# A change to a kernel

A Trainium2 kernel in Tile. Each change is traced through the code before it is run; then its result is given, and at the end why.

## The inputs

From the reference program:

~~~python
D_MODEL = 1024
BATCH = 1
SEQ = 128
DEPTH = 2
DEC_BATCH = 1
DEC_SEQ = 512
PAST_LEN = 128
GRID_W = 64
N_HEADS = 8
N_KV_HEADS = 2
HEAD_DIM = 64
Q_W = N_HEADS * HEAD_DIM
KV_W = N_KV_HEADS * HEAD_DIM
AXIS_DIM = HEAD_DIM // 2
ROPE_THETA = 10000.0
Q_BLOCK = 128
CONV_W = 512
CONV_K = 31
POOL_W = 512
POOL_GROUPS = 4
POOL_GC = POOL_W // POOL_GROUPS
POOL_WINDOWS = (2, 4, 8, 16)
SGU_W = 512
SGU_GROUPS = 4
SGU_GC = SGU_W // SGU_GROUPS
SGU_CHUNK = 128
BRANCH_W = 512
N_BRANCH = 4
D_FF = 4 * D_MODEL
IN_W = Q_W + 2 * KV_W + 2 * CONV_W + POOL_W + 2 * SGU_W
EPS = 1e-6
kernel_name = "hybrid_diffusion_prefix_trunk_step"
_drawn_inputs = setup_inputs
def setup_inputs(seed: int = 0) -> dict:
    key = jax.random.key(seed)
    ks = jax.random.split(key, 32)
    f32 = jnp.float32
    def nrm(k, shape, scale):
        return jax.random.normal(k, shape, f32) * scale
    D = D_MODEL
    return {
        'x_prompt': nrm(ks[0], (BATCH, SEQ, D), 1.0),
        'x_sample': nrm(ks[1], (DEC_BATCH, DEC_SEQ, D), 1.0),
        'cache_k': nrm(ks[2], (DEC_BATCH, DEPTH, PAST_LEN, N_KV_HEADS, HEAD_DIM), 1.0),
        'cache_v': nrm(ks[3], (DEC_BATCH, DEPTH, PAST_LEN, N_KV_HEADS, HEAD_DIM), 1.0),
        'c': nrm(ks[4], (DEC_BATCH, D), 1.0),
        'c_ctx': nrm(ks[5], (D,), 1.0),
        'w_mod': nrm(ks[6], (DEPTH, D, 6 * D), 0.5 * D ** -0.5),
        'b_mod': nrm(ks[7], (DEPTH, 6 * D), 0.01),
        'norm1_g': 1.0 + nrm(ks[8], (DEPTH, D), 0.05),
        'w_in': nrm(ks[9], (DEPTH, D, IN_W), D ** -0.5),
        'q_norm_g': 1.0 + nrm(ks[10], (DEPTH, HEAD_DIM), 0.05),
        'k_norm_g': 1.0 + nrm(ks[11], (DEPTH, HEAD_DIM), 0.05),
        'conv_w': nrm(ks[12], (DEPTH, CONV_K, CONV_W), CONV_K ** -0.5),
        'conv_b': nrm(ks[13], (DEPTH, CONV_W), 0.01),
        'conv_ln_g': 1.0 + nrm(ks[14], (DEPTH, CONV_W), 0.05),
        'conv_ln_b': nrm(ks[15], (DEPTH, CONV_W), 0.01),
        'pool_w': nrm(ks[16], (DEPTH, POOL_GROUPS, POOL_GC, POOL_GC), POOL_GC ** -0.5),
        'pool_scale': 1.0 + nrm(ks[17], (DEPTH, POOL_W), 0.05),
        'sgu_norm_g': 1.0 + nrm(ks[18], (DEPTH, SGU_W), 0.05),
        'sgu_w': nrm(ks[19], (DEPTH, SGU_GROUPS, SGU_CHUNK, SGU_CHUNK), SGU_CHUNK ** -0.5),
        'sgu_b': 1.0 + nrm(ks[20], (DEPTH, SGU_GROUPS, SGU_CHUNK), 0.01),
        'w_branch': nrm(ks[21], (DEPTH, N_BRANCH, BRANCH_W, D), BRANCH_W ** -0.5),
        'w_gate': nrm(ks[22], (DEPTH, D, N_BRANCH * D), D ** -0.5),
        'b_gate': nrm(ks[23], (DEPTH, N_BRANCH * D), 0.01),
        'w_out': nrm(ks[24], (DEPTH, D, D), D ** -0.5),
        'norm2_g': 1.0 + nrm(ks[25], (DEPTH, D), 0.05),
        'w_mlp_in': nrm(ks[26], (DEPTH, D, D_FF), D ** -0.5),
        'w_mlp_out': nrm(ks[27], (DEPTH, D_FF, D), D_FF ** -0.5),
        'final_norm_g': 1.0 + nrm(ks[28], (D,), 0.05),
    }
def setup_inputs(seed=0):
    import zlib
    import numpy as np
    out = dict(_drawn_inputs(seed))
    spreads = {}
    factors = {'cache_k': 8.0,
     'cache_v': 8.0,
     'q_norm_g': 8.0,
     'conv_b': 8.0,
     'conv_ln_g': 7.008,
     'conv_ln_b': 8.0,
     'pool_scale': 5.563,
     'sgu_norm_g': 7.077,
     'sgu_b': 8.0,
     'b_gate': 8.0}
    for name, (base, spread) in spreads.items():
        noise = np.random.default_rng([zlib.crc32(name.encode()), seed]).standard_normal(out[name].shape)
        drawn = base * np.exp(spread * noise) if base else spread * noise
        out[name] = __import__('jax').numpy.asarray(drawn.astype(out[name].dtype))
    for name, factor in factors.items():
        out[name] = (out[name] * factor).astype(out[name].dtype)
    return out
~~~

## The kernel

This version passes the check below.

~~~python
from contextlib import ExitStack, contextmanager
import numpy as np
import concourse.bass as bass
import concourse.tile as tile
from concourse import mybir
from concourse._compat import with_exitstack
F32 = mybir.dt.float32
F32R = mybir.dt.float32r
AF = mybir.ActivationFunctionType
ALU = mybir.AluOpType
AX = mybir.AxisListType
P = 128
D = 1024
KC = D // P
DEPTH = 2
SEQ = 128
LAT = 512
T = SEQ + LAT
TH = T // 2
PAST = 128
NH, NKV, HD = 8, 2, 64
HE = HD // 2
CONV_W, CONV_K = 512, 31
PADC = CONV_K // 2
CB = PADC + SEQ + PADC + LAT + PADC
CO = SEQ + PADC + LAT
NG = 4
WINDOWS = (2, 4, 8, 16)
PP = 8
PB = PP + SEQ + PP + LAT + PP
DFF = 4096
EPS = 1e-6
GRID_W = 64
CONV_LATER = 6000
DMA_AHEAD = 4
FILL = 1.4
TCARGS = dict(schedule_with_timeline_sim=True)
SEGS = ((0, SEQ, 1), (SEQ, T, 0))
HALVES = ((0, TH), (TH, T))
P0 = 512 - TH
BR_ORDER = (0, 3, 2, 1)
def _order():
    r = [("q", i) for i in range(4)] + [("k", 0), ("v", 0)] + [("a", i) for i in range(8)]
    gate = lambda b: [("g", b, m) for m in range(8)]
    branch = lambda b: [("b", b, m) for m in range(4)]
    r += gate(0) + [("sv", i) for i in range(4)] + branch(0) + [("u", i) for i in range(4)]
    r += gate(3) + [("p", i) for i in range(4)] + branch(3)
    r += gate(2) + branch(2) + gate(1) + branch(1)
    r += [("o", m) for m in range(8)] + [("i", 0, j) for j in range(8)]
    for b in range(4):
        if b < 3:
            r += [("i", b + 1, j) for j in range(8)]
        r += [("f", b, m) for m in range(8)]
    return r
ORDER = _order()
NS = len(ORDER)
C_BMOD, C_N1, C_N2, C_BG = 0, 48, 56, 64
C_CW, C_CB, C_LG, C_LB, C_PS = 96, 220, 224, 228, 232
C_QE, C_QO, C_KG, C_KS, C_FG = 236, 237, 238, 239, 240
NC = 248
def _f(x):
    return x.bitcast(F32)
def _run(g):
    try:
        while True:
            next(g)
    except StopIteration as e:
        return e.value
def _weave(main, other, ratio):
    live, due = [main, other], 0.0
    while live:
        due += ratio
        while main in live and (due >= 1 or other not in live):
            due -= 1
            if next(main, StopIteration) is StopIteration:
                live.remove(main)
        if other in live and next(other, StopIteration) is StopIteration:
            live.remove(other)
@with_exitstack
def trunk(ctx, tc, a, o):
    nc = tc.nc
    vec, act, pool, pe, sp = nc.vector, nc.scalar, nc.gpsimd, nc.tensor, nc.sync
    uid = [0]
    def nm(s):
        uid[0] += 1
        return f"{s}{uid[0]}"
    def opened(name):
        return tc.tile_pool(name=name, bufs=1, reuse_waits="tile")
    cst = ctx.enter_context(tc.tile_pool(name="cst", bufs=1))
    wp = ctx.enter_context(tc.tile_pool(name="wp", bufs=1))
    hp = ctx.enter_context(tc.tile_pool(name="hp", bufs=1))
    sm = ctx.enter_context(tc.tile_pool(name="sm", bufs=1))
    ctx.enter_context(tc.manual_schedule(engines={mybir.EngineType.PE, mybir.EngineType.SP}))
    def maker(p, tag, bufs, width):
        def mk(n=width, dt=F32, base=tag):
            return p.tile([P, n], dt, tag=tag, bufs=bufs, padded_shape=[P, width], name=nm(base))
        return mk
    hslot = maker(hp, "h", 16, T)
    gx = maker(hp, "gx", 8, T)
    tmp = maker(hp, "tmp", 6, CB)
    acc = []
    @contextmanager
    def banks(**bufs):
        with tc.tile_pool(name=nm("acc"), bufs=1, space=bass.MemoryType.PSUM, reuse_waits="tile") as p:
            acc.append((p, bufs))
            yield
            acc.pop()
    def psum(tag):
        p, bufs = acc[-1]
        return p.tile([P, 512 if tag in ("pt", "po") else 1024], F32, tag=tag, bufs=bufs[tag], name=nm(tag))
    def small(n, dt=F32, bufs=16):
        return sm.tile([P, n], dt, tag=f"sm{n}", bufs=bufs, name=nm("sm"))
    def const(n, name, dt=F32):
        return cst.tile([P, n], dt, tag=name, name=name)
    @contextmanager
    def later(n):
        save = tc.cur_priority
        tc.cur_priority = save + n
        yield
        tc.cur_priority = save
    ident, ones_d, ones_c, ones_q, ones_k = (const(P, n) for n in ("ident", "ones_d", "ones_c", "ones_q", "ones_k"))
    pfix = const(NG * 32, "pfix")
    epsc = const(4, "epsc")
    cvec = const(2 * KC, "cvec")
    silu = const(KC * 32, "silu")
    modc = [const(96, f"mod{l}") for l in range(DEPTH)]
    lcol = [const(NC, f"cols{l}") for l in range(DEPTH)]
    bgh = const(32, "bgh")
    cw = const(4 * CONV_K, "cw")
    sp.dma_start(out=cvec, in_=a["cvec"])
    x = [gx(base="x") for _ in range(KC)]
    for c in range(KC):
        pool.dma_start(out=x[c], in_=a["x"][c])
    for l in range(DEPTH):
        pool.dma_start(out=lcol[l], in_=a["cols"][l])
    for t, n in ((ident, "ident"), (ones_q, "ones_q"), (ones_k, "ones_k"), (pfix, "pfix")):
        pool.dma_start(out=t, in_=a[n])
    for n, e in enumerate((EPS, HD * EPS)):
        vec.memset(epsc[:, n:n + 1], e)
    eps1, eps_q = (epsc[:, n:n + 1] for n in range(2))
    vec.memset(ones_d, 1.0 / D)
    vec.memset(ones_c, 1.0 / CONV_W)
    vec.memset(silu, 0.0)
    sv3 = silu.rearrange("p (k m) -> p k m", m=32)
    th, t2 = small(2 * KC), small(2 * KC)
    act.activation(th, cvec, AF.Tanh, scale=0.5)
    vec.scalar_tensor_tensor(t2, th, 1.0, cvec, ALU.add, ALU.mult)
    vec.tensor_scalar(sv3[:, :, 0:2], t2.rearrange("p (k s) -> p k s", s=2), 0.5, None, ALU.mult)
    qd = [tc.dram_tile([NH, 4, HE, T], F32, name=f"qd{l}") for l in range(DEPTH)]
    kd = [tc.dram_tile([2, P, T], F32, name=f"kd{l}") for l in range(DEPTH)]
    xd = tc.dram_tile([KC, P, T], F32, name="xd")
    order = [(l, s) for l in range(DEPTH) for s in range(NS)]
    nxt = {"dma": 0, "split": 0, "use": 0}
    raws, ready = {}, {}
    split_on = [vec]
    def raw_tile():
        return wp.tile([P, 1024], F32, tag="raw", bufs=3, name=nm("raw"))
    def split(src, mk, n, eng=None, mkl=None):
        h, lo = mk(n, F32R, "h"), (mkl or mk)(n, F32R, "l")
        act.activation(h, src, AF.Copy)
        (eng or vec).tensor_tensor(lo, src, _f(h), ALU.subtract)
        return h, lo
    wh_, wl_ = maker(wp, "wh", 3, 1024), maker(wp, "wl", 3, 1024)
    def advance(i):
        last = len(order) - 1
        while nxt["dma"] <= min(i + DMA_AHEAD, last):
            l, s = order[nxt["dma"]]
            r = raw_tile()
            sp.dma_start(out=r, in_=a["slabs"][l, s])
            raws[nxt["dma"]] = r
            nxt["dma"] += 1
        while nxt["split"] <= min(i + 2, last):
            n = nxt["split"]
            ready[n] = split(raws.pop(n), wh_, 1024, split_on[0], wl_)
            nxt["split"] += 1
    def use(*key):
        i = nxt["use"]
        assert ORDER[order[i][1]] == key, (key, ORDER[order[i][1]])
        nxt["use"] += 1
        advance(i)
        return tuple(w.rearrange("p (k c) -> p k c", c=P) for w in ready.pop(i))
    def step(v, w, kk, xk, first, last):
        (wh, wl), (xh, xl) = w, xk
        for pi, (w_, x_) in enumerate(((wh, xh), (wh, xl), (wl, xh))):
            for c0, c1 in HALVES:
                pe.matmul(v[:, c0:c1], w_[:, kk, :], x_[:, c0:c1], start=first and pi == 0, stop=last and pi == 2)
    def mtile(w, acts, k0=0):
        v = psum("ps")[:, P0:P0 + T]
        for k, xk in enumerate(acts):
            step(v, w, k0 + k, xk, k == 0, k == len(acts) - 1)
            yield
        return v
    def mtiles(keys, acts):
        vs = [psum(t)[:, P0:P0 + T] for t in ("ps", "ps", "sc")]
        ws = [use(*key) for key in keys]
        for k, xk in enumerate(acts):
            for v, w in zip(vs, ws):
                step(v, w, k, xk, k == 0, k == len(acts) - 1)
            yield
        return vs
    def mm3(dst, w, xk, first, last):
        (wh, wl), (xh, xl) = w, xk
        pe.matmul(dst, wh, xh, start=first, stop=False)
        pe.matmul(dst, wh, xl, start=False, stop=False)
        pe.matmul(dst, wl, xh, start=False, stop=last)
    def rstd_from(v, n, eps_t, eps, mk):
        r, u = mk(n, F32, "r"), mk(n, F32, "u")
        act.activation(r, v, AF.Abs_reciprocal_sqrt, bias=eps_t)
        vec.scalar_tensor_tensor(u, r, -0.5, r, ALU.mult, ALU.mult)
        vec.scalar_tensor_tensor(u, v, eps, u, ALU.add, ALU.mult)
        vec.scalar_tensor_tensor(r, u, 1.5, r, ALU.add, ALU.mult)
        return r
    def colsum(ones, src, n=T):
        hn = (n + 1) // 2
        v = psum("sc")[:, 512 - hn:512 - hn + n]
        for c0, c1 in ((0, hn), (hn, n)):
            pe.matmul(v[:, c0:c1], ones, src[:, c0:c1], start=True, stop=True)
        return v
    def sumsq(acc, xk, n, mk):
        q = mk(n, F32, "sq")
        act.activation(q, xk, AF.Square)
        if acc is None:
            return q
        vec.tensor_tensor(acc, acc, q, ALU.add)
        return acc
    def mod3(l, v):
        return modc[l].rearrange("p (v c s) -> p v c s", v=6, s=2)[:, v]
    def mod_steps(l, g):
        loads = [(k, j) for k in range(KC) for j in range(2)]
        got = {}
        def fetch(n):
            if n < len(loads):
                k, j = loads[n]
                got[n] = raw_tile()
                sp.dma_start(out=got[n], in_=a["w_mod"][l, k * P:(k + 1) * P, (2 * g + j) * D:(2 * g + j + 1) * D])
        fetch(0)
        yield
        t = psum("pt")
        for n, (k, j) in enumerate(loads):
            fetch(n + 1)
            r = got.pop(n)
            for hh in range(2):
                q = 2 * j + hh
                pe.matmul(t[32 * q:32 * q + 32], sv3[:, k, :], r[:, hh * 512:(hh + 1) * 512], start=k == 0, stop=k == KC - 1)
            yield
        rows = tmp(512)
        act.activation(rows, t, AF.Copy)
        yield
        tr = psum("pt")
        for nb in range(4):
            pe.transpose(tr[:, nb * P:(nb + 1) * P], rows[:, nb * P:(nb + 1) * P], ident)
        tv = tr.rearrange("p (n q m) -> p q n m", q=4, m=32)
        bm = lcol[l][:, C_BMOD:C_BMOD + 48].rearrange("p (v c) -> p v c", v=6)
        for q in range(4):
            v, c0 = 2 * g + q // 2, (q % 2) * 4
            vec.tensor_tensor(mod3(l, v)[:, c0:c0 + 4, :], tv[:, q, :, 0:2],
                              bm[:, v, c0:c0 + 4, None].to_broadcast([P, 4, 2]), ALU.add)
        yield
    side = []
    def tick():
        while side:
            if next(side[0], StopIteration) is not StopIteration:
                return
            side.pop(0)
    def flush():
        while side:
            tick()
    def scale_of(l, v, cg):
        s3 = small(2 * KC).rearrange("p (c s) -> p c s", s=2)
        vec.scalar_tensor_tensor(s3, mod3(l, v), 1.0, lcol[l][:, cg:cg + KC, None].to_broadcast([P, KC, 2]), ALU.add, ALU.mult)
        return s3
    def normed(ss, av, bv):
        r = rstd_from(colsum(ones_d, ss), T, eps1, EPS, tmp)
        out = []
        for c in range(KC):
            h0 = tmp(T)
            h, lo = hslot(T, F32R), hslot(T, F32R)
            for c0, c1, s in SEGS:
                vec.scalar_tensor_tensor(h0[:, c0:c1], x[c][:, c0:c1], av[:, c, s:s + 1], r[:, c0:c1], ALU.mult, ALU.mult)
            for c0, c1, s in SEGS:
                act.activation(h[:, c0:c1], h0[:, c0:c1], AF.Identity, bias=bv[:, c, s:s + 1])
            for c0, c1, s in SEGS:
                vec.scalar_tensor_tensor(lo[:, c0:c1], h0[:, c0:c1], bv[:, c, s:s + 1], _f(h)[:, c0:c1], ALU.add, ALU.subtract)
            out.append((h, lo))
        return out
    def qk(l, h, ap):
        lc = lcol[l]
        pt_ = maker(ap, "p", 6, T)
        rC, rS = gx(), gx()
        pool.dma_start(out=rC, in_=a["rope"][0])
        pool.dma_start(out=rS, in_=a["rope"][1])
        pr, sq = {}, {}
        def take_q(i, v):
            grp, e = divmod(i, 2)
            pr[i] = tmp(T)
            act.activation(pr[i], v, AF.Copy, scale=lc[:, (C_QE, C_QO)[e]:(C_QE, C_QO)[e] + 1])
            sq[grp] = sumsq(sq.get(grp), v, T, pt_)
        def rope_q(grp):
            r = rstd_from(colsum(ones_q, sq[grp]), T, eps_q, HD * EPS, pt_)
            cr, sr = gx(), gx()
            vec.tensor_tensor(cr, rC, r, ALU.mult)
            vec.tensor_tensor(sr, rS, r, ALU.mult)
            for e in range(2):
                m1, m2 = gx(), gx()
                vec.tensor_tensor(m1, pr[2 * grp], (cr, sr)[e], ALU.mult)
                vec.tensor_tensor(m2, pr[2 * grp + 1], (sr, cr)[e], ALU.mult)
                vec.tensor_tensor(m1, m1, m2, (ALU.subtract, ALU.add)[e])
                for part, y in enumerate(split(m1, pt_, T)):
                    pool.dma_start(out=qd[l][4 * grp:4 * grp + 4, 2 * part + e], in_=_f(y))
        for i, v in enumerate((yield from mtiles([("q", 0), ("q", 1), ("q", 2)], h))):
            take_q(i, v)
        v = yield from mtile(use("q", 3), h)
        take_q(3, v)
        rope_q(0)
        v = yield from mtile(use("k", 0), h)
        kp, kq = tmp(T), tmp(T)
        ss = sumsq(None, v, T, pt_)
        act.activation(kp, v, AF.Copy)
        rope_q(1)
        v = yield from mtile(use("v", 0), h)
        r = rstd_from(colsum(ones_k, ss), T, eps1, EPS, pt_)
        vec.tensor_tensor(kp, kp, r, ALU.mult)
        for b in range(2):
            pool.dma_start(out=kq[64 * b:64 * b + 64], in_=kp[64 - 64 * b:128 - 64 * b])
        vec.scalar_tensor_tensor(kp, kp, lc[:, C_KG:C_KG + 1], rC, ALU.mult, ALU.mult)
        pool.dma_start(out=o["nk"][l], in_=kp[:, 0:SEQ])
        vec.scalar_tensor_tensor(kq, kq, lc[:, C_KS:C_KS + 1], rS, ALU.mult, ALU.mult)
        vec.tensor_tensor(kp[0:64], kp[0:64], kq[0:64], ALU.subtract)
        vec.tensor_tensor(kp[64:128], kp[64:128], kq[64:128], ALU.add)
        for part, y in enumerate(split(kp, pt_, T)):
            pool.dma_start(out=kd[l][part], in_=_f(y))
        ks = [[ap.tile([P, T + PAST], F32R, tag="kk", bufs=4, name=nm("kk")) for _ in range(2)] for _ in range(NKV)]
        for kv in range(NKV):
            ck = tmp(PAST)
            pool.dma_start(out=ck, in_=a["ck"][l, kv])
            act.activation(ks[kv][0][:, T:], ck, AF.Copy)
            vec.tensor_tensor(ks[kv][1][:, T:], ck, _f(ks[kv][0])[:, T:], ALU.subtract)
            for part in range(2):
                src = kd[l][part].rearrange("(e v i) t -> v e i t", e=2, v=2)[kv]
                for rep in range(2):
                    pool.dma_start(out=_f(ks[kv][part])[64 * rep:64 * rep + 64, 0:T], in_=src)
        vf = tmp(T)
        act.activation(vf, v, AF.Copy)
        pool.dma_start(out=o["nv"][l], in_=vf[:, 0:SEQ])
        vt = ap.tile([P, 6 * 256], F32R, tag="vt", bufs=1, name=nm("vt"))
        v5, f5 = (z.rearrange("p (b v q d) -> p b v q d", b=6, v=2, q=2) for z in (vt, _f(vt)))
        cv = tmp(P)
        pool.dma_start(out=cv, in_=a["cv"][l])
        c3 = cv.rearrange("p (v d) -> p v d", v=2)
        for kv in range(NKV):
            act.activation(v5[:, 5, kv, 0, :], c3[:, kv, :], AF.Copy)
            vec.tensor_tensor(v5[:, 5, kv, 1, :], c3[:, kv, :], f5[:, 5, kv, 0, :], ALU.subtract)
        def v_rows():
            pt = psum("sc")
            for b in range(5):
                pe.transpose(pt[:, b * P:(b + 1) * P], vf[:, b * P:(b + 1) * P], ident)
            pv = pt[:, 0:T].rearrange("p (b v d) -> p b v d", b=5, v=2)
            for kv in range(NKV):
                act.activation(v5[:, 0:5, kv, 0, :], pv[:, :, kv, :], AF.Copy)
                vec.tensor_tensor(v5[:, 0:5, kv, 1, :], pv[:, :, kv, :], f5[:, 0:5, kv, 0, :], ALU.subtract)
        return ks, vt.rearrange("p (b v m) -> p b v m", b=6, v=2), v_rows
    def attention(l, ks, vt, ap, bo):
        pt_ = maker(ap, "p", 6, T)
        hmk, lmk = maker(ap, "pth", 3, 512), maker(ap, "ptl", 3, 512)
        qt_ = maker(ap, "q", 2, T)
        parts = {}
        def scores(hd, q):
            kh, kl = ks[hd // 4]
            out = parts.setdefault(hd, [])
            for qt in range(4):
                v = psum("sc")[:, P0:P0 + T]
                lq = q[:, SEQ + qt * P:SEQ + (qt + 1) * P]
                for pi, kk in enumerate((kh, kl)):
                    for c0, c1 in HALVES:
                        pe.matmul(v[:, c0:c1], lq, kk[:, SEQ + c0:SEQ + c1], start=pi == 0, stop=pi == 1)
                nmax, s_, p_ = small(1), small(1), pt_()
                vec.tensor_reduce(nmax, v, axis=AX.X, op=ALU.max, negate=True)
                act.activation(p_, v, AF.Exp, bias=nmax, accum_out=s_)
                vec.reciprocal(s_, s_)
                vec.tensor_scalar(p_, p_, s_, None, ALU.mult)
                out.append(p_)
                yield
        def values(hd, ps_):
            pp = []
            po = None
            for j in range(6):
                if j < 5:
                    pt = psum("pt")
                    for qt in range(4):
                        pe.transpose(pt[:, qt * P:(qt + 1) * P], ps_[qt][:, j * P:(j + 1) * P], ident)
                    pp.append(split(pt, hmk, 512, None, lmk))
                if j > 0:
                    if po is None:
                        po = psum("po")
                    for pi in range(2):
                        pe.matmul(po, vt[:, j, hd // 4, :], pp[j - 1][pi], start=j == 1 and pi == 0, stop=j == 5 and pi == 1)
                yield
            merge(po, 0, T - SEQ, hd, SEQ)
        def merge(po, b0, n, hd, c0):
            hf = slice(64 * (hd % 2), 64 * (hd % 2) + 64)
            t = tmp(512)
            act.activation(t[0:64, 0:n], po[64:128, b0:b0 + n], AF.Copy)
            s_ = tmp(512)
            vec.tensor_tensor(s_[hf, 0:n], po[0:64, b0:b0 + n], t[0:64, 0:n], ALU.add)
            bh, bl = bo[hd // 2]
            act.activation(bh[hf, c0:c0 + n], s_[hf, 0:n], AF.Copy)
            last[0] = vec.tensor_tensor(bl[hf, c0:c0 + n], s_[hf, 0:n], _f(bh)[hf, c0:c0 + n], ALU.subtract).ins
        def context(kv):
            kh, kl = ks[kv]
            q = qt_(512, F32R)
            pool.dma_start(out=_f(q).rearrange("p (h t) -> p h t", h=4),
                           in_=qd[l][4 * kv:4 * kv + 4].rearrange("h e i t -> (e i) h t")[:, :, 0:SEQ])
            v = psum("sc")[:, 0:512]
            for i in range(4):
                for pi, kk in enumerate((kh, kl)):
                    pe.matmul(v[:, i * P:(i + 1) * P], q[:, i * P:(i + 1) * P], kk[:, 0:SEQ], start=pi == 0, stop=pi == 1)
            yield
            v3 = v.rearrange("p (h t) -> p h t", h=4)
            nmax, s_, p_ = small(4), small(4), pt_(512)
            vec.tensor_reduce(nmax, v3, axis=AX.X, op=ALU.max, negate=True)
            for i in range(4):
                act.activation(p_[:, i * P:(i + 1) * P], v[:, i * P:(i + 1) * P], AF.Exp, bias=nmax[:, i:i + 1], accum_out=s_[:, i:i + 1])
            vec.reciprocal(s_, s_)
            p3 = p_.rearrange("p (h t) -> p h t", h=4)
            vec.tensor_tensor(p3, p3, s_[:, :, None].to_broadcast([P, 4, P]), ALU.mult)
            yield
            yield
            pt = psum("pt")
            for i in range(4):
                pe.transpose(pt[:, i * P:(i + 1) * P], p_[:, i * P:(i + 1) * P], ident)
            pp = split(pt, hmk, 512, None, lmk)
            yield
            yield
            po = psum("po")
            for pi in range(2):
                pe.matmul(po, vt[:, 0, kv, :], pp[pi], start=pi == 0, stop=pi == 1)
            for i in range(4):
                merge(po, i * P, P, 4 * kv + i, 0)
            yield
        def fetch(hd):
            q = qt_(T, F32R)
            pool.dma_start(out=_f(q), in_=qd[l][hd])
            return q
        def steps(g, n):
            for _ in range(n):
                try:
                    next(g)
                except StopIteration as e:
                    return e.value
                yield
        q = fetch(0)
        cur = scores(0, q)
        yield from steps(cur, 4)
        for hd in range(NH):
            done = parts[hd]
            if hd + 1 < NH:
                q = fetch(hd + 1)
                cur = scores(hd + 1, q)
                yield from steps(cur, 2)
            yield from values(hd, done)
            if hd + 1 < NH:
                yield from steps(cur, 2)
        yield from context(0)
        yield from context(1)
    def conv_in(l, c, h, cv):
        g = yield from mtile(use("a", 2 * c), h)
        t = tmp(T)
        act.activation(t, g, AF.Tanh, scale=0.5)
        v = yield from mtile(use("a", 2 * c + 1), h)
        b = cv(CB)
        for p0, p1 in ((0, PADC), (PADC + SEQ, 2 * PADC + SEQ), (CB - PADC, CB)):
            pool.memset(b[:, p0:p1], 0.0)
        for c0, c1, b0 in ((0, SEQ, PADC), (SEQ, T, 2 * PADC + SEQ)):
            vec.scalar_tensor_tensor(b[:, b0:b0 + c1 - c0], t[:, c0:c1], 1.0, v[:, c0:c1], ALU.add, ALU.mult)
        return b
    def conv_taps(l, c, b, cv):
        y = cv(CO)
        vec.tensor_scalar(y, b[:, 0:CO], cw[:, c * CONV_K:c * CONV_K + 1], lcol[l][:, C_CB + c:C_CB + c + 1], ALU.mult, ALU.add)
        for j in range(1, CONV_K):
            vec.scalar_tensor_tensor(y, b[:, j:j + CO], cw[:, c * CONV_K + j:c * CONV_K + j + 1], y, ALU.mult, ALU.add)
        return y
    def conv_out(l, ys, bo, mk):
        lc = lcol[l]
        s = mk(CO)
        vec.tensor_tensor(s, ys[0], ys[1], ALU.add)
        for y in ys[2:]:
            vec.tensor_tensor(s, s, y, ALU.add)
        yield
        m = colsum(ones_c, s, CO)
        ss = None
        for y in ys:
            vec.tensor_tensor(y, y, m, ALU.subtract)
            ss = sumsq(ss, y, CO, mk)
        yield
        r = rstd_from(colsum(ones_c, ss, CO), CO, eps1, EPS, mk)
        hg = small(2 * NG)
        vec.tensor_scalar(hg, lc[:, C_LG:C_LG + 2 * NG], 0.5, None, ALU.mult)
        for c, y in enumerate(ys):
            vec.tensor_tensor(y, y, r, ALU.mult)
            t = mk(CO)
            act.activation(t, y, AF.Tanh, scale=hg[:, c:c + 1], bias=hg[:, NG + c:NG + c + 1])
            vec.tensor_scalar(y, y, hg[:, c:c + 1], hg[:, NG + c:NG + c + 1], ALU.mult, ALU.add)
            z = mk(T)
            for c0, c1, b0 in ((0, SEQ, 0), (SEQ, T, SEQ + PADC)):
                n = c1 - c0
                vec.scalar_tensor_tensor(z[:, c0:c1], t[:, b0:b0 + n], 1.0, y[:, b0:b0 + n], ALU.add, ALU.mult)
            bo.append(split(z, bslot[0], T))
    def gelu2(v, n):
        q, t = tmp(n), tmp(n)
        act.activation(q, v, AF.Square)
        vec.tensor_scalar(q, q, 0.044715, 1.0, ALU.mult, ALU.add)
        vec.tensor_tensor(q, q, v, ALU.mult)
        act.activation(t, q, AF.Tanh, scale=float(np.sqrt(2.0 / np.pi)))
        vec.scalar_tensor_tensor(q, t, 1.0, v, ALU.add, ALU.mult)
        return q
    def sgu_v(l, h, mk):
        ac = [psum(t) for t in ("sc", "pt", "po", "ps")]
        dst = [ac[0][:, 0:512], ac[0][:, 512:1024], ac[1], ac[2], ac[3][:, 0:512]]
        gr, sb, wr = mk(512), mk(512), mk(512)
        for t, n in ((gr, "sgu_g"), (wr, "sgu_w"), (sb, "sgu_b")):
            pool.dma_start(out=t, in_=a[n][l])
        sw = split(wr, mk, 512)
        for s in range(4):
            wh, wl = (w.rearrange("p k c -> p (k c)") for w in use("sv", s))
            for b in range(5):
                for kk in range(2):
                    k = 2 * s + kk
                    hh, hl = (z[:, b * P:(b + 1) * P] for z in h[k])
                    ws = slice(kk * 512, (kk + 1) * 512)
                    for pi, (x_, w_) in enumerate(((hh, wh), (hh, wl), (hl, wh))):
                        pe.matmul(dst[b], x_, w_[:, ws], start=k == 0 and pi == 0, stop=k == KC - 1 and pi == 2)
                yield
        vs, s_ = [], small(5)
        for b in range(5):
            q = gelu2(dst[b], 512)
            g, t = mk(512), tmp(512)
            vec.tensor_copy(g, q)
            act.activation(t, q, AF.Square, accum_out=s_[:, b:b + 1])
            vs.append(g)
        vec.tensor_scalar(s_, s_, 1.0 / CONV_W, 4 * EPS, ALU.mult, ALU.add)
        r, u = small(5), small(5)
        act.activation(r, s_, AF.Abs_reciprocal_sqrt)
        vec.scalar_tensor_tensor(u, r, -0.5, r, ALU.mult, ALU.mult)
        vec.tensor_tensor(u, u, s_, ALU.mult)
        vec.scalar_tensor_tensor(r, u, 1.5, r, ALU.add, ALU.mult)
        vn = []
        for b in range(5):
            vec.scalar_tensor_tensor(vs[b], vs[b], r[:, b:b + 1], gr, ALU.mult, ALU.mult)
            vn.append(split(vs[b], mk, 512))
        return vn, sw, sb
    def sgu_out(g, vn, sw, sb, h):
        v = yield from mtile(use("u", g), h)
        us = gelu2(v, T)
        t = psum("sc")
        cs = slice(g * P, (g + 1) * P)
        for b in range(5):
            mm3(t[:, b * P:(b + 1) * P], tuple(z[:, cs] for z in vn[b]), tuple(z[:, cs] for z in sw), True, True)
        y = tmp(T)
        y3, t3 = (z.rearrange("p (b i) -> p b i", i=P) for z in (y, t[:, 0:T]))
        vec.tensor_tensor(y3, t3, sb[:, None, cs].to_broadcast([P, 5, P]), ALU.add)
        vec.scalar_tensor_tensor(y, y, 0.5, us, ALU.mult, ALU.mult)
        return split(y, bslot[0], T)
    def pool_in(g, h, mk):
        v = yield from mtile(use("p", g), h)
        b = tmp(PB)
        for p0, p1 in ((0, PP), (PP + SEQ, 2 * PP + SEQ), (PB - PP, PB)):
            pool.memset(b[:, p0:p1], 0.0)
        parts = ((0, SEQ, PP), (SEQ, T, 2 * PP + SEQ))
        for c0, c1, b0 in parts:
            act.activation(b[:, b0:b0 + c1 - c0], v[:, c0:c1], AF.Copy)
        w = WINDOWS[g]
        cur, n, st = b, PB, 1
        bufs = [tmp(PB), tmp(PB)]
        while st < w:
            n -= st
            nx = bufs[0]
            pool.tensor_tensor(nx[:, 0:n], cur[:, 0:n], cur[:, st:st + n], ALU.add)
            cur, st = nx, 2 * st
            bufs.reverse()
        off = PP - w // 2
        fx = pfix[:, g * 32:(g + 1) * 32]
        for f0, b0 in ((0, 0), (8, SEQ - 8), (16, SEQ + PP), (24, SEQ + PP + LAT - 8)):
            pool.tensor_tensor(cur[:, off + b0:off + b0 + 8], cur[:, off + b0:off + b0 + 8], fx[:, f0:f0 + 8], ALU.mult)
        z = tmp(T)
        for c0, c1, b0 in parts:
            o0 = b0 - PP + off
            vec.scalar_tensor_tensor(z[:, c0:c1], cur[:, o0:o0 + c1 - c0], 1.0 / w, b[:, b0:b0 + c1 - c0], ALU.mult, ALU.subtract)
        return split(z, mk, T)
    def pool_out(l, zs, pw):
        out = []
        for g in range(NG):
            v = yield from mtile([w.rearrange("p (g d) -> p g d", g=NG) for w in pw], [zs[g]], k0=g)
            h, lo = bslot[0](T, F32R), bslot[0](T, F32R)
            sc = lcol[l][:, C_PS + g:C_PS + g + 1]
            act.activation(h, v, AF.Copy, scale=sc)
            vec.scalar_tensor_tensor(lo, v, sc, _f(h), ALU.mult, ALU.subtract)
            out.append((h, lo))
        return out
    def gate(bi, m, h, gs):
        v = yield from mtile(use("g", bi, m), h)
        g = gx()
        act.activation(g, v, AF.Tanh, scale=0.5, bias=bgh[:, bi * 8 + m:bi * 8 + m + 1])
        gs.append(g)
    def branch(bi, gs, br, merged, mg):
        for mp in range(4):
            w = use("b", bi, mp)
            for m in (2 * mp, 2 * mp + 1):
                v = yield from mtile(w, br, k0=4 * (m % 2))
                if merged[m] is None:
                    merged[m] = mg()
                    vec.scalar_tensor_tensor(merged[m], gs[m], 1.0, v, ALU.add, ALU.mult)
                else:
                    vec.scalar_tensor_tensor(gs[m], gs[m], 1.0, v, ALU.add, ALU.mult)
                    pool.tensor_tensor(merged[m], merged[m], gs[m], ALU.add)
                tick()
    def gates(bi, h):
        gs = []
        for m in range(KC):
            _run(gate(bi, m, h, gs))
            tick()
        return gs
    def residual(xc, v, gv, c):
        for c0, c1, s in SEGS:
            vec.scalar_tensor_tensor(xc[:, c0:c1], v[:, c0:c1], gv[:, c, s:s + 1], xc[:, c0:c1], ALU.mult, ALU.add)
    bslot, last = [None], [None]
    ss = None
    for c in range(KC):
        ss = sumsq(ss, x[c], T, tmp)
    main = ExitStack()
    main.enter_context(banks(ps=2, sc=1, pt=1, po=1))
    side.append(mod_steps(0, 0))
    flush()
    for l in range(DEPTH):
        lc = lcol[l]
        h = normed(ss, scale_of(l, 1, C_N1), mod3(l, 0))
        vec.tensor_scalar(bgh, lc[:, C_BG:C_BG + 32], 0.5, None, ALU.mult)
        vec.tensor_scalar(cw, lc[:, C_CW:C_CW + 4 * CONV_K], 0.5, None, ALU.mult)
        split_on[0] = pool
        with opened(f"mx{l}") as mx:
            bslot[0] = maker(mx, "bo", 8, T)
            cv = maker(mx, "cv", 5, CB)
            merged, gs, ys = [None] * KC, [], []
            with opened(f"at{l}") as ap:
                ks, vt, v_rows = _run(qk(l, h, ap))
                for c in range(2):
                    ys.append(_run(conv_in(l, c, h, cv)))
                v_rows()
                at = [(bslot[0](T, F32R), bslot[0](T, F32R)) for _ in range(4)]
                def fill():
                    for c in range(2, 4):
                        ys.append((yield from conv_in(l, c, h, cv)))
                    for m in range(KC):
                        yield from gate(0, m, h, gs)
                main.close()
                with banks(ps=1, sc=1, pt=3, po=1):
                    _weave(fill(), attention(l, ks, vt, ap, at), FILL)
                main.enter_context(banks(ps=2, sc=1, pt=1, po=1))
            with later(CONV_LATER), tc.issue_after(last[0]):
                ys = [conv_taps(l, c, b, cv) for c, b in enumerate(ys)]
            with opened(f"mg{l}") as mgp:
                mg = maker(mgp, "mg", 8, T)
                with opened(f"sg{l}") as gp:
                    mk = maker(gp, "v", 15, 512)
                    vn, sw, sb = _run(sgu_v(l, h, mk))
                    _run(branch(0, gs, at, merged, mg))
                    sg = [_run(sgu_out(g, vn, sw, sb, h)) for g in range(NG)]
                side.extend([mod_steps(l, 1), mod_steps(l, 2)])
                gs = gates(3, h)
                with opened(f"pl{l}") as gp:
                    mk = maker(gp, "z", 8, T)
                    zs = [_run(pool_in(g, h, mk)) for g in range(NG)]
                    wmk = maker(gp, "pw", 3, 512)
                    wr = wmk(512)
                    pool.dma_start(out=wr, in_=a["pool_w"][l])
                    pw = split(wr, wmk, 512)
                    _run(branch(3, gs, sg, merged, mg))
                    gs = gates(2, h)
                    po = _run(pool_out(l, zs, pw))
                    _run(branch(2, gs, po, merged, mg))
                with opened(f"co{l}") as gp:
                    co = []
                    steps = conv_out(l, ys, co, maker(gp, "c", 8, CO))
                    next(steps)
                    gs = []
                    for m in range(KC):
                        _run(gate(1, m, h, gs))
                        tick()
                        if m in (0, 2):
                            next(steps, None)
                    _run(branch(1, gs, co, merged, mg))
                flush()
                g1 = small(2 * KC).rearrange("p (c s) -> p c s", s=2)
                vec.tensor_scalar(g1, mod3(l, 2), 0.5, None, ALU.mult)
                x = [gx(base="x") for _ in range(KC)]
                for c in range(KC):
                    pool.dma_start(out=x[c], in_=(a["x"] if l == 0 else xd)[c])
                mh = [split(m, hslot, T) for m in merged]
        split_on[0] = vec
        ss = None
        for m in range(KC):
            residual(x[m], _run(mtile(use("o", m), mh)), g1, m)
            ss = sumsq(ss, x[m], T, tmp)
        h = normed(ss, scale_of(l, 4, C_N2), mod3(l, 3))
        with opened(f"ml{l}") as mp:
            fslot = maker(mp, "f", 32, T)
            def relu2(v):
                r = tmp(T)
                act.activation(r, v, AF.Relu)
                vec.tensor_tensor(r, r, r, ALU.mult)
                return split(r, fslot, T)
            def mlp_in(b):
                out = []
                if b == 0:
                    out += [relu2(v) for v in _run(mtiles([("i", 0, j) for j in range(3)], h))]
                for j in range(len(out), 8):
                    out.append(relu2(_run(mtile(use("i", b, j), h))))
                return out
            f = mlp_in(0)
            if l + 1 < DEPTH:
                side.append(mod_steps(l + 1, 0))
            ss = None
            for b in range(4):
                fn = mlp_in(b + 1) if b < 3 else None
                for m in range(KC):
                    residual(x[m], _run(mtile(use("f", b, m), f)), mod3(l, 5), m)
                    tick()
                    if b == 3:
                        ss = sumsq(ss, x[m], T, tmp)
                        if l + 1 < DEPTH:
                            pool.dma_start(out=xd[m], in_=x[m])
                f = fn
        flush()
    r = rstd_from(colsum(ones_d, ss), T, eps1, EPS, tmp)
    main.close()
    for c in range(KC):
        y = tmp(T)
        vec.scalar_tensor_tensor(y, x[c], lcol[0][:, C_FG + c:C_FG + c + 1], r, ALU.mult, ALU.mult)
        sp.dma_start(out=o["y"][c], in_=y)
def _kslab(w):
    k = w.shape[0] // P
    return w.reshape(k, P, w.shape[1]).transpose(1, 0, 2).reshape(P, -1)
def _slab(key, w):
    kind, i2 = key[0], 2 * np.arange(HE)
    o1 = NH * HD
    o2 = o1 + P
    o3 = o2 + P
    o4 = o3 + 2 * CONV_W
    o5 = o4 + 512
    if kind == "g":
        c = key[1] * D + key[2] * P
        return _kslab(w["w_gate"][:, c:c + P])
    if kind == "b":
        return np.concatenate([_kslab(w["w_branch"][key[1]][:, m * P:(m + 1) * P]) for m in (2 * key[2], 2 * key[2] + 1)], axis=1)
    if kind == "o":
        return _kslab(w["w_out"][:, key[1] * P:(key[1] + 1) * P])
    if kind == "i":
        c = key[1] * 1024 + key[2] * P
        return _kslab(w["w_mlp_in"][:, c:c + P])
    if kind == "f":
        return _kslab(w["w_mlp_out"][key[1] * 1024:(key[1] + 1) * 1024, key[2] * P:(key[2] + 1) * P])
    n = key[1]
    if kind == "sv":
        return _kslab(w["w_in"][2 * n * P:(2 * n + 2) * P, o5 + 512:o5 + 1024])
    cols = {
        "q": lambda: np.concatenate([h * HD + i2 + n % 2 for h in range(4 * (n // 2), 4 * (n // 2) + 4)]),
        "k": lambda: np.concatenate([o1 + kv * HD + i2 + e for e in range(2) for kv in range(2)]),
        "v": lambda: np.arange(o2, o3),
        "a": lambda: o3 + (CONV_W if n % 2 == 0 else 0) + (n // 2) * P + np.arange(P),
        "p": lambda: o4 + n * P + np.arange(P),
        "u": lambda: o5 + n * P + np.arange(P),
    }[kind]()
    return _kslab(w["w_in"][:, cols])
def _slabs(w):
    return np.stack([_slab(k, w) for k in ORDER])
def _col(v):
    return np.asarray(v).reshape(-1, P).T
def _cols(l, i):
    t = np.zeros((P, NC), np.float32)
    t[:, C_BMOD:C_BMOD + 48] = _col(i["b_mod"][l])
    t[:, C_N1:C_N1 + 8] = _col(i["norm1_g"][l])
    t[:, C_N2:C_N2 + 8] = _col(i["norm2_g"][l])
    t[:, C_BG:C_BG + 32] = _col(i["b_gate"][l])
    t[:, C_CW:C_CW + 124] = i["conv_w"][l].reshape(CONV_K, 4, P).transpose(2, 1, 0).reshape(P, -1)
    t[:, C_CB:C_CB + 4] = _col(i["conv_b"][l])
    t[:, C_LG:C_LG + 4] = _col(i["conv_ln_g"][l])
    t[:, C_LB:C_LB + 4] = _col(i["conv_ln_b"][l])
    t[:, C_PS:C_PS + 4] = _col(i["pool_scale"][l])
    qg, kg = i["q_norm_g"][l], i["k_norm_g"][l]
    t[:, C_QE] = np.tile(qg[0::2], 4)
    t[:, C_QO] = np.tile(qg[1::2], 4)
    t[:, C_KG] = np.concatenate([kg[0::2]] * 2 + [kg[1::2]] * 2)
    t[:, C_KS] = np.concatenate([kg[1::2]] * 2 + [kg[0::2]] * 2)
    t[:, C_FG:C_FG + 8] = _col(i["final_norm_g"])
    return t
def _shape_constants():
    n = np.arange(LAT)
    inv = np.float32(10000.0) ** (-np.arange(0, HE, 2, dtype=np.float32) / np.float32(HE))
    ang = np.concatenate([(n // GRID_W).astype(np.float32)[:, None] * inv,
                          (n % GRID_W).astype(np.float32)[:, None] * inv], axis=1)
    rope = np.zeros((2, P, T), np.float32)
    rope[0, :, :SEQ] = 1.0
    rope[0, :, SEQ:] = np.tile(np.cos(ang).T, (4, 1))
    rope[1, :, SEQ:] = np.tile(np.sin(ang).T, (4, 1))
    fix = np.ones((P, NG, 32), np.float32)
    for g, w in enumerate(WINDOWS):
        for f0, n_, t0 in ((0, SEQ, 0), (8, SEQ, SEQ - 8), (16, LAT, 0), (24, LAT, LAT - 8)):
            t = np.arange(t0, t0 + 8)
            cnt = np.clip(t - w // 2 + w, 0, n_) - np.clip(t - w // 2, 0, n_)
            fix[:, g, f0:f0 + 8] = (w / cnt).astype(np.float32)
    p = np.arange(P)
    oq = (p[:, None] // 32 == p[None] // 32).astype(np.float32)
    ok = ((p[:, None] // 32) % 2 == (p[None] // 32) % 2).astype(np.float32) / HD
    return {"rope": rope, "pfix": fix.reshape(P, -1), "ones_q": oq, "ones_k": ok, "ident": np.eye(P, dtype=np.float32)}
def _arrays(i):
    x = np.concatenate([i["x_prompt"][0].T, i["x_sample"][0].T], axis=1)
    r = {"x": x.reshape(KC, P, T)}
    r["cvec"] = np.stack([_col(i["c"][0]), _col(i["c_ctx"])], axis=2).reshape(P, -1)
    r["w_mod"] = i["w_mod"]
    ws = ("w_in", "w_gate", "w_branch", "w_out", "w_mlp_in", "w_mlp_out")
    r["slabs"] = np.stack([_slabs({k: i[k][l] for k in ws}) for l in range(DEPTH)])
    r["cols"] = np.stack([_cols(l, i) for l in range(DEPTH)])
    ck = i["cache_k"][0].transpose(0, 2, 3, 1).reshape(DEPTH, NKV, HE, 2, PAST).transpose(0, 1, 3, 2, 4)
    r["ck"] = np.concatenate([ck, ck], axis=2).reshape(DEPTH, NKV, P, PAST)
    r["cv"] = i["cache_v"][0].reshape(DEPTH, PAST, P)
    r["sgu_g"] = np.repeat(i["sgu_norm_g"][:, None, :], P, axis=1)
    r["sgu_w"] = i["sgu_w"].transpose(0, 3, 1, 2).reshape(DEPTH, P, 512)
    r["sgu_b"] = np.repeat(i["sgu_b"].reshape(DEPTH, 1, 512), P, axis=1)
    r["pool_w"] = i["pool_w"].transpose(0, 2, 1, 3).reshape(DEPTH, P, 512)
    r.update(_shape_constants())
    return {k: np.ascontiguousarray(v) for k, v in r.items()}
_OUTS = {"y": (KC, P, T), "nk": (DEPTH, P, SEQ), "nv": (DEPTH, P, SEQ)}
def kernel(**inputs):
    import concourse.bacc as _bacc
    from concourse.bass_utils import run_bass_kernel_spmd as _run
    arrays = {f"in_{k}": v for k, v in _arrays({k: np.asarray(v) for k, v in inputs.items()}).items()}
    nc = _bacc.Bacc("TRN2", target_bir_lowering=False, num_devices=1)
    a = {k[3:]: nc.dram_tensor(k, v.shape, mybir.dt.from_np(v.dtype), kind="ExternalInput").ap() for k, v in arrays.items()}
    o = {k: nc.dram_tensor(f"out_{k}", s, F32, kind="ExternalOutput").ap() for k, s in _OUTS.items()}
    with tile.TileContext(nc, **TCARGS) as tc:
        trunk(tc, a, o)
    r = _run(nc, [arrays], core_ids=[0]).results[0]
    y = r["out_y"].reshape(D, T).T
    nk = r["out_nk"].reshape(DEPTH, 2, NKV, HE, SEQ).transpose(0, 4, 2, 3, 1).reshape(1, DEPTH, SEQ, NKV, HD)
    nv = r["out_nv"].reshape(DEPTH, NKV, HD, SEQ).transpose(0, 3, 1, 2)[None]
    return y[None, :SEQ], y[None, SEQ:], nk, nv
~~~

## The check

Each version is built for the chip and then run in the instruction-level simulator with its race detector on. The run must end, and the outputs must be finite and agree with the reference within bounds. A version can fail by a data race, a semaphore race, a deadlock, NaN or inf, wrong values, a read of memory that it has not written, or a refusal by the build. The simulator fills memory that was never written with NaN and refuses most reads of bytes that still belong to an earlier tile. Tile gives a tile its slot at its first write; tiles of one tag take their slots in the order in which the code first writes them, while other ready work may be reordered; a deadlock over slots is found when the kernel is built.

## Change 1, to the kernel above

~~~diff
--- before.py
+++ after.py
@@ -33,7 +33,7 @@
 GRID_W = 64
 CONV_LATER = 6000
 DMA_AHEAD = 4
-FILL = 1.4
+FILL = 0.7
 TCARGS = dict(schedule_with_timeline_sim=True)
 SEGS = ((0, SEQ, 1), (SEQ, T, 0))
 HALVES = ((0, TH), (TH, T))
@@ -285,7 +285,7 @@
         return out
     def qk(l, h, ap):
         lc = lcol[l]
-        pt_ = maker(ap, "p", 6, T)
+        pt_ = maker(ap, "p", 8, T)
         rC, rS = gx(), gx()
         pool.dma_start(out=rC, in_=a["rope"][0])
         pool.dma_start(out=rS, in_=a["rope"][1])
@@ -360,42 +360,35 @@
                 vec.tensor_tensor(v5[:, 0:5, kv, 1, :], pv[:, :, kv, :], f5[:, 0:5, kv, 0, :], ALU.subtract)
         return ks, vt.rearrange("p (b v m) -> p b v m", b=6, v=2), v_rows
     def attention(l, ks, vt, ap, bo):
-        pt_ = maker(ap, "p", 6, T)
-        hmk, lmk = maker(ap, "pth", 3, 512), maker(ap, "ptl", 3, 512)
-        qt_ = maker(ap, "q", 2, T)
-        parts = {}
-        def scores(hd, q):
-            kh, kl = ks[hd // 4]
-            out = parts.setdefault(hd, [])
+        pt_ = maker(ap, "p", 8, T)
+        hmk, lmk = maker(ap, "pth", 2, 512), maker(ap, "ptl", 2, 512)
+        qt_ = maker(ap, "q", 2, 512)
+        parts, halves = {}, {}
+        def scores(hd, qt, q):
+            v = psum("sc")[:, P0:P0 + T]
+            lq = q[:, qt * P:(qt + 1) * P]
+            for pi, kk in enumerate(ks[hd // 4]):
+                for c0, c1 in HALVES:
+                    pe.matmul(v[:, c0:c1], lq, kk[:, SEQ + c0:SEQ + c1], start=pi == 0, stop=pi == 1)
+            nmax, s_, p_ = small(1), small(1), pt_()
+            vec.tensor_reduce(nmax, v, axis=AX.X, op=ALU.max, negate=True)
+            act.activation(p_, v, AF.Exp, bias=nmax, accum_out=s_)
+            vec.reciprocal(s_, s_)
+            vec.tensor_scalar(p_, p_, s_, None, ALU.mult)
+            parts[hd, qt] = p_
+        def turn(hd, j):
+            pt = psum("pt")
             for qt in range(4):
-                v = psum("sc")[:, P0:P0 + T]
-                lq = q[:, SEQ + qt * P:SEQ + (qt + 1) * P]
-                for pi, kk in enumerate((kh, kl)):
-                    for c0, c1 in HALVES:
-                        pe.matmul(v[:, c0:c1], lq, kk[:, SEQ + c0:SEQ + c1], start=pi == 0, stop=pi == 1)
-                nmax, s_, p_ = small(1), small(1), pt_()
-                vec.tensor_reduce(nmax, v, axis=AX.X, op=ALU.max, negate=True)
-                act.activation(p_, v, AF.Exp, bias=nmax, accum_out=s_)
-                vec.reciprocal(s_, s_)
-                vec.tensor_scalar(p_, p_, s_, None, ALU.mult)
-                out.append(p_)
-                yield
-        def values(hd, ps_):
-            pp = []
-            po = None
-            for j in range(6):
-                if j < 5:
-                    pt = psum("pt")
-                    for qt in range(4):
-                        pe.transpose(pt[:, qt * P:(qt + 1) * P], ps_[qt][:, j * P:(j + 1) * P], ident)
-                    pp.append(split(pt, hmk, 512, None, lmk))
-                if j > 0:
-                    if po is None:
-                        po = psum("po")
-                    for pi in range(2):
-                        pe.matmul(po, vt[:, j, hd // 4, :], pp[j - 1][pi], start=j == 1 and pi == 0, stop=j == 5 and pi == 1)
-                yield
-            merge(po, 0, T - SEQ, hd, SEQ)
+                pe.transpose(pt[:, qt * P:(qt + 1) * P], parts[hd, qt][:, j * P:(j + 1) * P], ident)
+            halves[hd, j] = split(pt, hmk, 512, None, lmk)
+        def values(hd, j):
+            if j == 0:
+                parts["po"] = psum("po")
+            po = parts["po"]
+            for pi in range(2):
+                pe.matmul(po, vt[:, 1 + j, hd // 4, :], halves[hd, j][pi], start=j == 0 and pi == 0, stop=j == 4 and pi == 1)
+            if j == 4:
+                merge(po, 0, T - SEQ, hd, SEQ)
         def merge(po, b0, n, hd, c0):
             hf = slice(64 * (hd % 2), 64 * (hd % 2) + 64)
             t = tmp(512)
@@ -416,7 +409,7 @@
                     pe.matmul(v[:, i * P:(i + 1) * P], q[:, i * P:(i + 1) * P], kk[:, 0:SEQ], start=pi == 0, stop=pi == 1)
             yield
             v3 = v.rearrange("p (h t) -> p h t", h=4)
-            nmax, s_, p_ = small(4), small(4), pt_(512)
+            nmax, s_, p_ = small(4), small(4), tmp(512)
             vec.tensor_reduce(nmax, v3, axis=AX.X, op=ALU.max, negate=True)
             for i in range(4):
                 act.activation(p_[:, i * P:(i + 1) * P], v[:, i * P:(i + 1) * P], AF.Exp, bias=nmax[:, i:i + 1], accum_out=s_[:, i:i + 1])
@@ -438,30 +431,29 @@
                 merge(po, i * P, P, 4 * kv + i, 0)
             yield
         def fetch(hd):
-            q = qt_(T, F32R)
-            pool.dma_start(out=_f(q), in_=qd[l][hd])
+            q = qt_(512, F32R)
+            pool.dma_start(out=_f(q), in_=qd[l].rearrange("h e i t -> h (e i) t")[hd, :, SEQ:T])
             return q
-        def steps(g, n):
-            for _ in range(n):
-                try:
-                    next(g)
-                except StopIteration as e:
-                    return e.value
+        side_units = {4: context(0), 6: context(1)}
+        q = fetch(0)
+        for hd in range(NH + 1):
+            nq = fetch(hd + 1) if hd + 1 < NH else None
+            for u in ("S0", "T0", "S1", "T1", "V0", "S2", "T2", "V1", "S3", "T3", "V2", "T4", "V3", "V4"):
+                i = int(u[1])
+                if u[0] == "S" and hd < NH:
+                    scores(hd, i, q)
+                elif u[0] == "T" and hd:
+                    turn(hd - 1, i)
+                elif u[0] == "V" and hd:
+                    values(hd - 1, i)
+                else:
+                    continue
                 yield
-        q = fetch(0)
-        cur = scores(0, q)
-        yield from steps(cur, 4)
-        for hd in range(NH):
-            done = parts[hd]
-            if hd + 1 < NH:
-                q = fetch(hd + 1)
-                cur = scores(hd + 1, q)
-                yield from steps(cur, 2)
-            yield from values(hd, done)
-            if hd + 1 < NH:
-                yield from steps(cur, 2)
-        yield from context(0)
-        yield from context(1)
+                if hd in side_units and i % 2 == 0:
+                    if next(side_units[hd], StopIteration) is StopIteration:
+                        del side_units[hd]
+                    yield
+            q = nq
     def conv_in(l, c, h, cv):
         g = yield from mtile(use("a", 2 * c), h)
         t = tmp(T)
~~~

### Trace

1. The diff, hunk by hunk.
- `FILL = 0.7`: the ratio in `_weave` between `fill()` and `attention(...)`; it touches no buffer directly.
- `qk`: tag "p" of pool `at{l}` goes from 6 to 8 slots of [128, 640] fp32.
- `attention`: "p" 8, "pth" and "ptl" 3 to 2 (width 512), "q" keeps 2 slots but its width goes from 640 to 512. `scores`, `values` and the new `turn` become single units; the results live in `parts` and `halves`.
- `context`: `p_` comes from `tmp(512)` instead of "p".
- `fetch`: loads only columns `SEQ:T`; the `(e i)` rows give 128 partitions.
- New driver loop: 9 trips of up to 14 units, with `side_units = {4: context(0), 6: context(1)}` stepped after units whose index is even.
- Unchanged: `banks(ps=1, sc=1, pt=3, po=1)`.

2. Space. "p" grows by 2 × 640 × 4 = 5120 B per partition. "pth" and "ptl" each lose 512 × 4 = 2048 B, and "q" loses 2 × 128 × 4 = 1024 B. The net is 5120 − 4096 − 1024 = 0. The pool is the same size; closed.

3. Is the new `fetch` operand right? `qd[l]` is [8, 4, 32, 640]; `"h e i t -> h (e i) t"` merges adjacent contiguous dimensions, and `[hd, :, SEQ:T]` is [128, 512], the shape of `qt_(512, F32R)`. The four e rows are still high even, high odd, low even, low odd, as `split` stored them with `2 * part + e`. `lq = q[:, qt * P:(qt + 1) * P]` drops the SEQ offset, which fits the narrower load. For qt = 3 it reads 384:512. Closed.

4. Values of the main path. `values(hd, j)` uses `vt[:, 1 + j, ...]`, so j = 0..4 reads blocks 1..5; the old loop used `vt[:, j]` with `pp[j - 1]` for j = 1..5. Start falls on j = 0 with pi = 0 and stop on j = 4 with pi = 1. `turn` covers columns 0..639 of each `p_`, the 640 keys that begin at SEQ. The same sums result.

5. Does "p" with 8 slots suffice? On trip hd, S0..S3 write four new tiles while T0..T4 read the four of hd − 1. Those of hd − 2 had their last read at T4 of trip hd − 1, earlier in the code. Eight live at most. Closed by the unit order.

6. "pth" and "ptl" with 2 slots, without context. T0 and T1 take both; V0 frees the first before T2; V1 frees the second before T3; V2 precedes T4. Closed for plain trips.

7. "q" on plain trips. Before trip 0, `fetch(0)`; at the top of trip 0, `fetch(1)`. On trip hd, `fetch(hd + 1)` needs the slot of head hd − 1, whose last reader was S3 of the previous trip. Two slots are exactly enough, with both taken during the whole scores part of a trip.

8. Does context fit into trip 4? At the top of trip 4, `nq = fetch(5)` is written, in the slot of head 3. Live: q of head 4, needed by S0, S1, S2, S3 of this trip, and q of head 5, needed on trip 5. After S0 the index is 0 and `hd in side_units` holds, so `next(side_units[4])` runs the first part of `context(0)`:
`q = qt_(512, F32R)`, then `pool.dma_start(out=_f(q)...)`, then `pe.matmul(v[:, i * P:(i + 1) * P], q[...], kk[:, 0:SEQ], ...)`.
This is a third "q" tile against two slots. Its first write, the DMA, must wait for a release.

9. Which release can come? The slot of head 5 is read on trip 5. The slot of head 4 is released after S3 of trip 4. Both are matmuls on PE. The PE stream is under `tc.manual_schedule(engines={mybir.EngineType.PE, mybir.EngineType.SP})`, which keeps the code's order for PE. In that order stand S0 of head 4, context's eight score matmuls, then T0, S1, T1, V0, S2, and so on to S3. Context's matmuls need its q, that q needs a slot, the slot needs S3, and S3 stands behind context's matmuls. This is a cycle, independent of timing and of `FILL`.

10. Could another order of allocation escape it? Tiles of one tag are first written in code order, so context's q comes after `fetch(5)`. Even if it came before, `fetch(5)` is needed only on trip 5; but the code writes `nq = fetch(hd + 1)` before the units, so the slot is gone. In the old code `context(0)` ran after all heads, when no q of a head was still needed, so two slots sufficed there.

11. Does PSUM repeat the pattern? Context's parts fall after S0, T0, V0, S2, T2, V2: scores; softmax; nothing; transposes and split; nothing; `po = psum("po")` with its matmuls. The sixth comes after V2. Head 3's accumulator was opened by `parts["po"] = psum("po")` at V0 and is read by `merge` only after V4. With `po=1`, context's matmuls need the bank that V3 and V4, later on PE, must first finish with. A second cycle of the same kind, standing further on.

12. "pth" on trip 4. Context's split after S2 takes the slot V0 freed, so T2's split waits for V1. V1 stands after T2's transposes on PE but needs no T2 split, and "pt" has three banks; T2 then proceeds. T3's split waits for V2 in the same way. No cycle from this tag.

13. "sc" with one slot: context writes v after S0 and reads it in its second part after T0, before S1 takes the slot. S0's v is freed by the Exp and the max, which are not on PE. Closed. `tmp(512)` for `p_` is held from T0 to S2 with six slots and few others live; it closes as well.

14. Weighing. Shapes, values and space of the rewritten units hold. Two faults remain, both certain on every schedule: the third "q" tile on trip 4, met first, and the second "po" tile after V2 of the same trip. Both are waits for a slot whose releasing matmuls stand behind the waiting matmul on PE. The forecast is a deadlock over slots, found when the kernel is built, in layer 0 at head 4.

Verdict before the run: it deadlocks (chance of passing: 3 in 100).

### Result

The version deadlocked.

~~~text
DeadlockException: Deadlock detected!
Tile q334_1722 (needed by I-1723, InstDMACopy from kernel.py::404) is waiting for a slot of tag 'q' of pool 'at0' (bufs=2); all of that tag's slots are held by q284_1514, q324_1689.
Tile h362_1852 (needed by I-1854, InstActivation from kernel.py::160) is waiting for a slot of tag 'wh' of pool 'wp' (bufs=3); all of that tag's slots are held by h266_1414, h298_1559, h331_1711.
Tile raw399_2013 (needed by I-2014, InstDMACopy from kernel.py::169) is waiting for a slot of tag 'raw' of pool 'wp' (bufs=3); all of that tag's slots are held by raw297_1557, raw330_1709, raw361_1850.
If the tiles on a line above must be live at the same time, raise bufs= for their tag or give some of them another tag.
  line 831, in kernel: with tile.TileContext(nc, **TCARGS) as tc:
~~~

## Trying a fix

Steps 8 and 9 found this: q334_1722 is the third "q" tile, while q284_1514 and q324_1689 (heads 4 and 5) hold both slots. Step 11 found the second cycle, over "po". Context needs another tag for its q, and its "po" part after V4.

~~~diff
--- before.py
+++ after.py
@@ -401,5 +401,5 @@
         def context(kv):
             kh, kl = ks[kv]
-            q = qt_(512, F32R)
+            q = tmp(512, F32R)
             pool.dma_start(out=_f(q).rearrange("p (h t) -> p h t", h=4),
                            in_=qd[l][4 * kv:4 * kv + 4].rearrange("h e i t -> (e i) h t")[:, :, 0:SEQ])
@@ -417,4 +417,6 @@
             p3 = p_.rearrange("p (h t) -> p h t", h=4)
             vec.tensor_tensor(p3, p3, s_[:, :, None].to_broadcast([P, 4, P]), ALU.mult)
+            yield
+            yield
             yield
             yield
~~~

Context's q leaves "q" to the heads at no cost in space. Two more yields put its transposes after V2 and its "po" matmuls after V4, whose merge frees the bank without PE. Its split takes the slot V2 frees; T4's split waits for V3, which needs no T4. The risk is "tmp": six slots now also hold q and a longer-lived p_, but the merges release theirs without PE. A further hidden cycle is the main doubt. Chance of passing: 88 in 100.

The patched version passed the check.

The pass confirms that no slot cycle remains and that the values hold; it was not run on a chip. The patch cures the fault and keeps context inside trips 4 and 6. It gives up the earlier place of context's transposes and "po" matmuls, and context's q now shares the six "tmp" slots. A third "q" slot would also break the cycle over "q", if 2048 B can be found for it. The two yields were not tested alone, so their need rests on the count in step 11 and not on a run.

## Why change 1 failed

The rule comes from the section on the check: a tile takes its slot at its first write, tiles of one tag in code order, and a cycle over slots stops the build. PE's order is kept, so when a slot's last reader is on PE, it must stand there before every PE instruction that needs the tile waiting for that slot, directly or through another engine. The instruction that waits on another engine may be written before that reader, as T4's split is before V3 in the patched version. In the kernel before the change this held because `yield from context(0)` came after every head, when no head's q was still to be read and the last `merge` of a head had been written.

On a chip. The build stops while the instructions are being ordered, so no program exists and nothing reaches a chip.

The trace in hindsight. The forecast of a deadlock in layer 0 at head 4 was right. Steps 8 and 9 decided it and hold. Step 11's second cycle recounts as stated, but the message does not name it and no run showed it alone. The patched version lacks it, as context's "po" part now runs after V4. The pass also fits steps 3 to 6.

To carry over. When a unit is moved into a pipelined loop on an engine kept in code order, count, for each tag it allocates, the tiles live at its new place, and check that on that engine each slot's last reader, or what that reader waits for there, stands before the first instruction there that needs the tile waiting for that slot, directly or through another engine.
